# A change to a kernel

A Trainium2 kernel in raw Bass. Each change is traced through the code before it is run; then its result is given, and at the end why.

## The inputs

From the reference program:

~~~python
D_MODEL = 1024
BATCH = 1
SEQ = 2048
DEPTH = 1
DEC_BATCH = 8
DEC_SEQ = 4
PAST_LEN = 16384
PAGE_SIZE = 128
MIX_W = D_MODEL
H_GLA = 4
DV_GLA = MIX_W // 2 // H_GLA
DK_GLA = DV_GLA // 2
GLA_RANK = 16
GLA_TAU = 16.0
H_GDN = 4
DK_GDN = MIX_W // 2 // H_GDN
DV_GDN = DK_GDN
GDN_CONV_W = 4
D_FF = ((8 * D_MODEL // 3) + 127) // 128 * 128
FFN_CONV_W = 3
CHUNK = 32
EPS = 1e-6
GLA_QK = H_GLA * DK_GLA
GLA_V = H_GLA * DV_GLA
GDN_QK = H_GDN * DK_GDN
GDN_V = H_GDN * DV_GDN
GDN_CONV_C = 2 * GDN_QK + GDN_V
IN_SIZES = [GLA_QK, GLA_QK, GLA_V, GLA_V, GLA_RANK, GDN_CONV_C, GDN_V, H_GDN, H_GDN]
N_IN = sum(IN_SIZES)
IN_IDX = list(np.cumsum(IN_SIZES)[:-1].tolist())
kernel_name = "hymba_gla_gdn_convffn_step"
_drawn_inputs = setup_inputs
def setup_inputs(seed: int = 0) -> dict:
    key = jax.random.key(seed)
    ks = jax.random.split(key, 24)
    nrm = jax.random.normal
    f32 = jnp.float32
    dt_min, dt_max = 0.001, 0.1
    dt0 = jnp.exp(jax.random.uniform(ks[13], (DEPTH, H_GDN), f32) * (np.log(dt_max) - np.log(dt_min)) + np.log(dt_min))
    return {
        "x_prompt": nrm(ks[0], (BATCH, SEQ, D_MODEL), f32),
        "x_sample": nrm(ks[1], (DEC_BATCH, DEC_SEQ, D_MODEL), f32),
        "state_gla": 0.3 * nrm(ks[2], (DEPTH, DEC_BATCH, H_GLA, DK_GLA, DV_GLA), f32),
        "state_gdn": 0.1 * nrm(ks[3], (DEPTH, DEC_BATCH, H_GDN, DK_GDN, DV_GDN), f32),
        "state_gdn_conv": nrm(ks[4], (DEPTH, DEC_BATCH, GDN_CONV_W - 1, GDN_CONV_C), f32),
        "state_ffn_conv": nrm(ks[5], (DEPTH, DEC_BATCH, FFN_CONV_W - 1, 2 * D_FF), f32),
        "norm1_g": 1.0 + 0.02 * nrm(ks[6], (DEPTH, D_MODEL), f32),
        "w_in": nrm(ks[7], (DEPTH, D_MODEL, N_IN), f32) * D_MODEL ** -0.5,
        "gla_w_a2": nrm(ks[8], (DEPTH, GLA_RANK, GLA_QK), f32) * GLA_RANK ** -0.5,
        "gla_b_a": 0.1 * nrm(ks[9], (DEPTH, GLA_QK), f32),
        "gla_norm_g": 1.0 + 0.02 * nrm(ks[10], (DEPTH, DV_GLA), f32),
        "gdn_conv_w": nrm(ks[11], (DEPTH, GDN_CONV_W, GDN_CONV_C), f32) * GDN_CONV_W ** -0.5,
        "gdn_a_log": jnp.log(jax.random.uniform(ks[12], (DEPTH, H_GDN), f32, 1.0, 16.0)),
        "gdn_dt_bias": dt0 + jnp.log(-jnp.expm1(-dt0)),
        "gdn_norm_g": 1.0 + 0.02 * nrm(ks[14], (DEPTH, DV_GDN), f32),
        "w_out": nrm(ks[15], (DEPTH, MIX_W, D_MODEL), f32) * MIX_W ** -0.5,
        "norm2_g": 1.0 + 0.02 * nrm(ks[16], (DEPTH, D_MODEL), f32),
        "w_up": nrm(ks[17], (DEPTH, D_MODEL, 2 * D_FF), f32) * D_MODEL ** -0.5,
        "ffn_conv_w": nrm(ks[18], (DEPTH, FFN_CONV_W, 2 * D_FF), f32) * FFN_CONV_W ** -0.5,
        "w_down": nrm(ks[19], (DEPTH, D_FF, D_MODEL), f32) * D_FF ** -0.5,
        "norm_f_g": 1.0 + 0.02 * nrm(ks[20], (D_MODEL,), f32),
    }
def setup_inputs(seed=0):
    import zlib
    import numpy as np
    out = dict(_drawn_inputs(seed))
    spreads = {}
    factors = {'gla_norm_g': 6.229, 'gdn_norm_g': 7.196, 'norm2_g': 2.864, 'norm_f_g': 2.95}
    for name, (base, spread) in spreads.items():
        noise = np.random.default_rng([zlib.crc32(name.encode()), seed]).standard_normal(out[name].shape)
        drawn = base * np.exp(spread * noise) if base else spread * noise
        out[name] = __import__('jax').numpy.asarray(drawn.astype(out[name].dtype))
    for name, factor in factors.items():
        out[name] = (out[name] * factor).astype(out[name].dtype)
    return out
~~~

## The kernel

This version passes the check below. Parts that the changes do not touch are left out, as marked.

~~~python
import math
from contextlib import ExitStack
import concourse.bass as bass
from concourse import mybir
F32 = mybir.dt.float32
I32 = mybir.dt.int32
ALU = mybir.AluOpType
ACT = mybir.ActivationFunctionType
AX_X = mybir.AxisListType.X
D = 1024
T = 2048
NB, TS = 8, 4
S = NB * TS
C = 128
TILES = T // C
KT = D // C
H = 4
DKA, DV = 64, 128
RANK = 16
QKV = 3 * H * DV
CT = QKV // C
NIN = 3608
GROUPS = 8
PARTS = 4 * GROUPS
GW = NIN // GROUPS
O_QA, O_VA, O_GA, O_LOW, O_QKV, O_Z, O_BETA, O_DEC = 0, 512, 1024, 1536, 1552, 3088, 3600, 3604
EPS = 1e-6
ABS_BITS = 0x7FFFFFFF
SPANS = [64, 32, 16, 8, 4, 2, 1]
NL = len(SPANS)
SAMPLE_LEVELS = [NL - 2, NL - 1]
E_LAST, E_ZERO = NL, NL + 1
NE = NL + 2
ROUNDS = (NL + 1) // 2
# ... lines 35 to 40 left out
def mixers(nc, x_prompt, x_sample, state_gla, state_gdn, state_conv, norm1_g, w_in, w_a2, b_a,
           gla_g, conv_w, a_log, dt_bias, gdn_g, w_out, norm2_g, resid, hn_t,
           gla_p, gdn_p, conv_p, gla_s, gdn_s, conv_s):
    with ExitStack() as ctx:
        def sb(name, shape, dt=F32):
            return ctx.enter_context(nc.sbuf_tensor(name, shape, dt))
        bank = [ctx.enter_context(nc.psum_tensor(f"mixer_bank{i}", [C, 512], F32)) for i in range(8)]
        w = sb("w_in_sb", [C, KT, NIN])
        ident = sb("ident", [C, C])
        ones = sb("ones", [C, C])
        level = sb("level", [C, NL, C])
# ... lines 52 to 65 left out
        cw = sb("cw", [C, CT, 28])
        one, eps, eps4, lnq, spare = (sb(x, [C, 1]) for x in ("one", "eps", "eps4", "lnq", "spare"))
        xt = sb("xt", [C, D])
        yo = sb("yo", [C, D])
        xr = sb("xr", [C, D])
        yn = xr
        hs = yo[:, :].rearrange("p (k i) -> p k i", k=KT)
        wo = [sb(f"wo{i}", [C, 512]) for i in range(4)]
        y_ss = sb("y_ss", [C, 1])
        y_ln = sb("y_ln", [C, 1])
        y_rs = sb("y_rs", [C, 1])
# ... lines 77 to 79 left out
        hnt = sb("hnt", [C, KT, C])
        proj = sb("proj", [C, NIN])
# ... lines 82 to 92 left out
        at = sb("at", [C, 2, 2, C])
        hgla = sb("hgla", [C, H, DV])
        gate = sb("gate", [C, 2, H, DV])
# ... lines 96 to 98 left out
        cx = sb("cx", [C, CT, 3 + C])
        junk = cx[:, 0:KT, 3:3 + C]
        cv = sb("cv", [C, CT, C])
        th = sb("th", [C, CT, C])
# ... lines 103 to 110 left out
        qe_, ex_, th_ = (v[:].rearrange("p l g i -> p (l g i)") if v is not th else
# ... lines 112 to 116 left out
        kb, kh, vb = (shared(th_, i) for i in range(3))
        hgdn = sb("hgdn", [C, H, DV])
        osq = [cv[:, 8:12, :], kb]
        taps = [v.rearrange("p h v -> p (h v)") for v in (osq[0], osq[1], ug[:, :, :])]
# ... lines 121 to 127 stand in the diff
            names = " ".join("abc"[:len(dims)])
            return v.rearrange(f"p ({names}) -> p {names}", **dict(zip("abc", dims)))
        hs_gla = after_w(0, H * NB * DV, H, NB, DV)
        hs_gdn = after_w(4096, H * NB * DV, H, NB, DV)
# ... lines 132 to 140 left out
        s_w_loaded = [sem(f"w_loaded{g}") for g in range(GROUPS)]
# ... lines 142 to 157 left out
        s_proj_out = sem("proj_out")
        s_turned = sem("turned")
        s_qka_out = sem("qka_out")
        s_cx_out = sem("cx_out")
        s_low_out = sem("low_out")
        s_va_copied = sem("va_copied")
        s_gates_tanh = sem("gates_tanh")
        s_gates_silu = sem("gates_silu")
        s_gates_made = sem("gates_made")
        s_tap = sem("tap")
        s_halo_kept = sem("halo_kept")
# ... lines 169 to 187 left out
        s_at_done = sem("at_done")
        s_at_level = sem("at_level")
# ... lines 190 to 242 left out
        s_mix_turned = sem("mix_turned")
        s_mix_out = sem("mix_out")
        s_out_out = sem("out_out")
        s_wo_loaded = [sem(f"wo_loaded{i}") for i in range(4)]
        s_wo_used = sem("wo_used")
        s_xr_loaded = sem("xr_loaded")
        s_y_made = sem("y_made")
        s_y_squared = sem("y_squared")
        s_y_lned = sem("y_lned")
        s_y_rsed = sem("y_rsed")
        s_yn_made = sem("yn_made")
# ... lines 254 to 260 left out
        s_masked_k = sem("masked_k")
# ... lines 262 to 266 left out
        s_held = sem("held")
# ... lines 268 to 273 stand in the diff
        def _(sp):
            sp.dma_start(xt[:, :], x_prompt[0:C, :]).then_inc(s_x_loaded, 16)
            def w_group(g):
                cols = slice(g * GW, (g + 1) * GW)
# ... lines 278 to 282 left out
            for dst, src in ((wa2[:, :], w_a2),
# ... lines 284 to 289 left out
                sp.dma_start(dst, src, allow_slow_non_contiguous=True).then_inc(s_consts_loaded, 16)
# ... lines 291 to 300 left out
            def wo_chunks(j, last):
                for i in range(4, last):
                    sp.wait_ge(s_wo_used, 16 * j + i - 3)
                    wo_chunk(j, i)
            def out_stores(t, rows, columns, n, reload):
                sp.wait_ge(s_y_made, t)
                sp.dma_start(resid[rows, :], yo[0:n, :]).then_inc(s_resid_stored, 16)
# ... lines 308 to 310 left out
                sp.sem_inc(s_held, 1)
                sp.dma_start(hn_out[:, :, columns], hs[:, :, 0:n]).then_inc(s_hs_stored, 16)
            hn_out = hn_t.rearrange("(k p) n -> p k n", p=C)
            def reload_prompt(rows):
                return lambda: sp.dma_start(xr[:, :], x_prompt[rows, :]).then_inc(s_xr_loaded, 16)
# ... lines 316 to 334 left out
            sp.wait_ge(s_proj_out, GROUPS * TILES)
            sp.dma_start(conv_p, proj[C - 3:C, O_QKV:O_QKV + QKV]).then_inc(s_conv_stored, 16)
            wo_chunks(t - 1, 20)
            out_stores(t, slice((t - 1) * C, t * C), slice((t - 1) * C, t * C), C, reload_prompt(slice(t * C, t * C + C)))
            sp.wait_ge(s_proj_out, GROUPS * (TILES + 1))
# ... lines 340 to 370 left out
        def _(gp):
            gp.memset(ident[:, :], 0.0).then_inc(s_ident_made, 1)
# ... lines 373 to 380 left out
            gp.memset(level[:, :, :], 0.0).then_inc(s_masks_made, 1)
# ... lines 382 to 412 left out
            def add_residual(t, rows):
                gp.wait_ge(s_out_out, 2 * t)
# ... lines 415 to 426 stand in the diff
                gp.wait_ge(s_proj_out, n * GROUPS)
                gp.wait_ge(s_og_done, t)
                gp.wait_ge(s_sg_done, t)
                gp.sem_inc(s_held, 1)
                gp.tensor_copy(va[0:N, :, :], proj[0:N, O_VA:O_VA + H * DV]
                               .rearrange("p (h v) -> p h v", h=H)).then_inc(s_va_copied, 1)
                gp.wait_ge(s_gates_silu, n * 2)
                gp.wait_ge(s_masks_made, 7)
                for g in range(2):
                    x = gp.tensor_tensor(gate[0:N, g, :, :], gate[0:N, g, :, :],
                                         gains[0:N, g, :].unsqueeze(1).to_broadcast([N, H, DV]), ALU.mult)
# ... lines 438 to 440 left out
                m = incl_s if sample else incl
# ... lines 442 to 449 stand in the diff
                    x = gp.tensor_tensor(ke[:, l, :, 0:N], qka[:, 2:4, 0:N], ex[:, l, :, 0:N], ALU.mult)
                x.then_inc(s_ke_made, 1)
                gp.wait_ge(s_qe_made, 2 * n)
                for l in list(levels)[half:]:
# ... lines 454 to 466 stand in the diff
                    gp.wait_ge(s_lt_made, n)
                    gp.wait_ge(s_p_done, base + a)
                    gp.tensor_tensor(ltm[0:N, :, 0:N], lt[0:N, :, 0:N],
                                     level[0:N, l, 0:N].unsqueeze(1).to_broadcast([N, H, N]), ALU.mult)\
# ... lines 471 to 474 left out
            gp.wait_ge(s_proj_done, GROUPS * (TILES + 1))
# ... lines 476 to 478 left out
            rows = rows_s[:, :].unsqueeze(2)
            gp.wait_ge(s_proj_done, GROUPS * n)
# ... lines 481 to 483 left out
            x.then_inc(s_masked_k, 1)
            gp.wait_ge(s_kh_made, n)
            for b in range(NB):
# ... lines 487 to 493 stand in the diff
                pe.wait_ge(s_x_normed, m)
                pe.wait_ge(s_proj_out, GROUPS * (m - 1))
                for k in range(KT):
                    x = pe.transpose(heads(k // 4)[:, k % 4, 0:N], xt[0:N, k * C:(k + 1) * C],
                                     ident[0:N, 0:N])
                x.then_inc(s_hn_turned, 1)
            def project(m, part, N):
                g, quarter = divmod(part, 4)
# ... lines 502 to 515 stand in the diff
            def project_out(t, part, N, banks_free):
                e, quarter = divmod(part, 4)
# ... lines 518 to 527 stand in the diff
                for k in range(KT):
                    x = pe.transpose(heads(k // 4)[:, k % 4, 0:N], yn[0:N, k * C:(k + 1) * C],
                                     ident[0:N, 0:N])
                x.then_inc(s_y_turned, 1)
            def turn_heads(t, N):
                pe.wait_ge(s_proj_out, GROUPS * t + 4)
# ... lines 534 to 542 left out
            def mixer(t, n, sample, fill, turn_y, following):
                N = S if sample else C
                levels = list(SAMPLE_LEVELS if sample else range(NL))
                pe.wait_ge(s_proj_out, n * GROUPS - 1)
# ... lines 547 to 549 left out
                for p in range(3):
                    for g in range(4):
                        c0 = O_QKV + (4 * p + g) * C
                        x = pe.transpose(heads(3 + p)[:, g, 0:N], proj[0:N, c0:c0 + C], ident[0:N, 0:N])
                    x.then_inc(s_turned, 1)
                pe.wait_ge(s_low_out, n)
                for g in range(2):
# ... lines 557 to 569 stand in the diff
                    for h in range(H):
                        x = pe.matmul(heads(2)[:, h, 0:N], ones[0:N, :], ug[0:N, h, 0:N],
                                      start=True, stop=True)
                else:
# ... lines 574 to 580 stand in the diff
                pe.wait_ge(s_a_abs, n)
                pe.wait_ge(s_a_min, n)
                for a, l in enumerate(levels + [NL]):
                    if a // 2 * 2 <= half < a // 2 * 2 + 2 and a % 2 == 0 or a == half == 1:
# ... lines 585 to 591 stand in the diff
                        lhs = ke[p0:p0 + 64, l, h // 2, 0:N] if l < NL else qka[p0:p0 + 64, 2 + h // 2, 0:N]
                        rhs = qe[p0:p0 + 64, l, h // 2, 0:N] if l < NL else qka[p0:p0 + 64, h // 2, 0:N]
                        x = pe.matmul(heads(5 + 2 * (h % 2))[0:N, 2 * (a % 2) + h // 2, 0:N], lhs, rhs,
                                      start=True, stop=True)
                    if a % 2 or l == NL:
                        x.then_inc(s_at_done, 1)
# ... lines 598 to 617 left out
                def gla_out():
                    pe.wait_ge(s_va_copied, n)
                    pe.wait_ge(s_at_level, (NL + 1) * t + len(levels) + 1)
# ... lines 621 to 666 left out
                def turn_mixed(g):
# ... lines 668 to 672 left out
                    x.then_inc(s_mix_turned, 1)
                for a in range(len(levels)):
                    if a == 5:
                        turn_mixed(0)
                    pe.wait_ge(s_ltm_made, NL * t + a + 1)
                    pe.wait_ge(s_xi_new, (NL - 1) * t + a)
# ... lines 679 to 683 left out
                    pe.wait_ge(s_p_out, NL * t + a + 1)
                    pe.wait_ge(s_xit_new, NL * t + a)
# ... lines 686 to 721 left out
                pe.wait_ge(s_xi_new, (NL - 1) * t + len(levels) - 1)
# ... lines 723 to 744 left out
                if sample:
                    pe.wait_ge(s_masked_k, 1)
# ... lines 747 to 758 left out
                    pe.wait_ge(s_masked_k, 2)
# ... lines 760 to 772 left out
            for part in range(PARTS):
                if part % 4 == 0:
                    pe.wait_ge(s_w_loaded[part // 4], 16)
# ... lines 776 to 786 left out
            turn_heads(0, C)
# ... lines 788 to 798 stand in the diff
                    pe.wait_ge(s_proj_out, GROUPS * (t + 1) + 4)
                    y_turn(t, C)
                return turn
            def turn_last_y():
                pe.wait_ge(s_out_out, 2 * TILES)
# ... lines 804 to 816 left out
            mixer(t, t + 1, True, fills(t, None, lambda: pe.wait_ge(s_proj_out, GROUPS * (TILES + 1))),
                  turn_last_y, None)
            t = TILES + 1
            for part in range(8):
                project_out(t, part, S, lambda: pe.wait_ge(s_sd_new, TILES + 2 * H))
            pe.wait_ge(s_out_out, 2 * t)
            y_turn(t, S)
        @block.scalar
        def _(act):
            def front_norm(m, N, steps):
# ... lines 827 to 831 left out
                if 1 in steps:
                    act.wait_ge(s_x_squared, m)
                    act.activation(x_ln[0:N, :], x_ss[0:N, :], ACT.Ln, scale=1.0 / D, bias=eps[0:N, :])\
                        .then_inc(s_x_lned, 1)
                if 2 in steps:
                    act.wait_ge(s_x_lned, m)
# ... lines 838 to 849 stand in the diff
                               accum_out=y_ss[0:N, :]).then_inc(s_y_squared, 1)
            def y_log(t, N):
                act.wait_ge(s_y_squared, t)
                act.activation(y_ln[0:N, :], y_ss[0:N, :], ACT.Ln, scale=1.0 / D, bias=eps[0:N, :])\
                    .then_inc(s_y_lned, 1)
# ... lines 855 to 860 stand in the diff
                act.wait_ge(s_turned, 5 * t + 2)
                act.wait_ge(s_a_done, t)
                act.copy(lowt[:, 0:N], bank[6][0:RANK, 0:N]).then_inc(s_low_out, 1)
                act.wait_ge(s_halo_kept, t + 1)
                for p in range(3):
# ... lines 866 to 872 left out
                    x.then_inc(s_cx_out, 1)
# ... lines 874 to 880 left out
                act.activation(dexp[0:N, :], dabs[0:N, :], ACT.Exp, scale=-1.0).then_inc(s_d_exp, 1)
# ... lines 882 to 889 left out
                act.wait_ge(s_at_done, ROUNDS * t)
# ... lines 891 to 893 left out
                act.copy(qka[:, 2:4, 0:N], heads(2)[:, 2:4, 0:N]).then_inc(s_qka_out, 1)
                act.wait_ge(s_proj_out, n * GROUPS)
                act.wait_ge(s_o_gated, 2 * t)
                for g, c0 in enumerate((O_GA, O_Z)):
                    act.activation(gate[0:N, g, :, :], proj[0:N, c0:c0 + H * DV]
                                   .rearrange("p (h v) -> p h v", h=H), ACT.Tanh, scale=0.5)\
                        .then_inc(s_gates_tanh, 1)
# ... lines 901 to 908 stand in the diff
                        x = act.activation(ex[:, l, :, 0:N], ex[:, l, :, 0:N], ACT.Exp, scale=-1.0 / 16)
# ... lines 910 to 929 stand in the diff
                act.wait_ge(s_dmin_made, n)
                act.activation(dtt[0:N, :, 0:N], dtt[0:N, :, 0:N], ACT.Exp).then_inc(s_dtt_made, 1)
                fill(1)
                if out:
                    if not sample:
                        act.wait_ge(s_halo_kept, n + 1)
# ... lines 936 to 944 left out
                act.activation(th[:, 0:4, 0:N], th[:, 0:4, 0:N], ACT.Exp, scale=-0.5, bias=lnq[:, :])
                act.activation(th[:, 4:8, 0:N], th[:, 4:8, 0:N], ACT.Exp, scale=-0.5)\
# ... lines 947 to 952 stand in the diff
                act.copy(ked[0:N, :], bank[6][0:N, 256:512]).then_inc(s_ked_out, 1)
                fill(2)
# ... lines 955 to 966 left out
                act.wait_ge(s_mix_turned, 2 * t)
# ... lines 968 to 971 left out
                for g in range(4, GROUPS - 1):
                    fill(g)
                act.wait_ge(s_wt_done, n)
                act.wait_ge(s_u_done, t)
# ... lines 976 to 982 stand in the diff
                act.copy(uu[0:N, :, :], heads(2)[0:N, :, :]).then_inc(s_u_out, 1)
                keep_mixed(0)
                act.activation(spare[0:N, :], one[0:N, :], ACT.Ln)
                act.wait_ge(s_od_done, n)
# ... lines 987 to 992 stand in the diff
            act.wait_ge(s_consts_loaded, 7 * 16)
            act.activation(expa[:, :], alog[:, :], ACT.Exp).then_inc(s_expa_made, 1)
            for g in range(GROUPS):
                evacuate(1, g, C)
                if g == 1:
                    for p in range(3):
                        act.wait_ge(s_cw_turned, p + 1)
                        act.copy(cw[:, 4 * p:4 * p + 4, :], heads(5 + p)[:, :, 0:28]).then_inc(s_cw_out, 1)
            front_norm(2, C, range(3))
            def fills(n, m):
# ... lines 1003 to 1011 stand in the diff
            def last_fill(g):
# ... lines 1013 to 1022 left out
            for e in range(2):
                evacuate_out(TILES + 1, e, S)
# ... lines 1025 to 1030 stand in the diff
                dve.wait_ge(s_x_rsed, m)
                dve.tensor_scalar(xt[0:N, :], xt[0:N, :], x_rs[0:N, :], None, ALU.mult)\
                    .then_inc(s_x_normed, 1)
            def front_out(m, N):
                dve.wait_ge(s_hn_turned, m)
                dve.wait_ge(s_proj_done, GROUPS * (m - 1))
# ... lines 1037 to 1047 left out
            def mixer(t, n, sample, out, front):
                N = S if sample else C
                levels = list(SAMPLE_LEVELS if sample else range(NL))
                dve.wait_ge(s_g_made, t)
                dve.wait_ge(s_d_exp, t)
                dve.wait_ge(s_proj_out, n * GROUPS)
                dve.sem_inc(s_held, 1)
                dve.tensor_tensor(drel[0:N, :], proj[0:N, O_DEC:O_DEC + H], dtb[0:N, :], ALU.add)\
                    .then_inc(s_d_rel, 1)
# ... lines 1057 to 1066 stand in the diff
                        if sample:
                            src = cx[:, c, 0:NB * 7].rearrange("p (b i) -> p b i", b=NB)[:, :, tap:tap + TS]
                            dst = cv[:, c, 0:S].rearrange("p (b i) -> p b i", b=NB)
                        else:
                            src, dst = cx[:, c, tap:tap + C], cv[:, c, :]
                        if tap == 0:
                            x = dve.tensor_scalar(dst, src, cw[:, c, 0:1], None, ALU.mult)
                        else:
# ... lines 1075 to 1086 stand in the diff
                dve.wait_ge(s_d_sum, n)
                dve.wait_ge(s_expa_made, 1)
# ... lines 1089 to 1118 left out
                if sample:
                    for l in levels + [E_LAST, E_ZERO]:
                        x = dve.tensor_scalar(ex[:, l, :, 0:N].bitcast(I32), ex[:, l, :, 0:N].bitcast(I32),
                                              ABS_BITS, None, ALU.bitwise_and)
                else:
# ... lines 1124 to 1146 stand in the diff
                dve.tensor_scalar(hbeta[0:N, :], tbeta[0:N, :], 1.0, 0.25, ALU.add, ALU.mult)\
# ... lines 1148 to 1150 left out
                dve.tensor_copy(gcol[0:N, :], bank[6][0:N, 128:132])
                dve.tensor_copy(gend[0:N, :], bank[6][0:N, 132:136]).then_inc(s_gcol_out, 1)
                dve.wait_ge(s_gcol_out, n)
                dve.tensor_tensor(gdist[0:N, :], gend[0:N, :], gcol[0:N, :], ALU.subtract)\
# ... lines 1155 to 1162 stand in the diff
                x.then_inc(s_qe_made, 1)
                for l in levels[half:]:
# ... lines 1165 to 1170 stand in the diff
                                                 in0=th[:, 4 * p:4 * p + 4, 0:N], scalar=1.0,
                                                 in1=cv[:, 4 * p:4 * p + 4, 0:N], op0=ALU.add, op1=ALU.mult)
# ... lines 1173 to 1188 left out
                dve.tensor_tensor(dti[0:N, :, 0:N], dtt[0:N, :, 0:N],
                                  m_.unsqueeze(1).to_broadcast([N, H, N]), ALU.mult)\
                    .then_inc(s_dti_made, 1)
# ... lines 1192 to 1206 stand in the diff
                                          th[:, 4 * p:4 * p + 4, 0:N], ALU.mult)
# ... lines 1208 to 1225 left out
                dve.wait_ge(s_ltm_made, NL * t)
# ... lines 1227 to 1256 left out
                dve.tensor_reduce(o_ss[0:N, 0, :], osq[0][0:N, :, :], AX_X, ALU.add).then_inc(s_o_summed, 1)
# ... lines 1258 to 1266 left out
                for a in range(len(levels)):
                    last = a == len(levels) - 1
                    extra = NL - len(levels) if last else 0
                    dve.wait_ge(s_p_done, NL * t + a + 1)
                    if a == 0:
                        dve.wait_ge(s_x_identity, n)
                    dve.wait_ge(s_dx_done, NL * t + a)
# ... lines 1274 to 1276 left out
                    if a == 0:
                        dve.wait_ge(s_p_out, NL * t + 1)
                        dve.tensor_tensor(xi[0:N, :, 0:N], xi[0:N, :, 0:N], pp[0:N, :, 0:N], ALU.add)\
                            .then_inc(s_xi_new, 1)
                    dve.wait_ge(s_dx_done, NL * t + a + 1)
                    if a:
                        dve.wait_ge(s_xi_new, (NL - 1) * t + a)
                        dve.wait_ge(s_xit_new, NL * t + a)
# ... lines 1285 to 1299 left out
                dve.tensor_reduce(o_ss[0:N, 1, :], osq[1][0:N, :, :], AX_X, ALU.add).then_inc(s_o_summed, 1)
# ... lines 1301 to 1311 left out
                if sample:
# ... lines 1313 to 1326 left out
                    for pos in range(8):
# ... lines 1328 to 1330 left out
                        dve.tensor_tensor(hs_gla[r, h, 4 * q:4 * q + 4, :], hs_gla[r, h, 4 * q:4 * q + 4, :],
                                          heads(3 + pos % 2)[r], ALU.add).then_inc(s_sg_new, 1)
                    for pos in range(8):
                        h, q = divmod(pos, 2)
                        dve.wait_ge(s_sd_done, TILES + pos + 1)
                        dve.tensor_tensor(hs_gdn[:, h, 4 * q:4 * q + 4, :], hs_gdn[:, h, 4 * q:4 * q + 4, :],
                                          heads(pos % 2), ALU.add).then_inc(s_sd_new, 1)
# ... lines 1338 to 1343 left out
            dve.memset(cx[:, :, 0:3], 0.0).then_inc(s_halo_kept, 1)
            dve.memset(at[:, :, :], 0.0).then_inc(s_at_cleared, 1)
# ... lines 1346 to 1357 left out
            dve.tensor_copy(cx[:, :, 0:NB * 7].rearrange("p c (b i) -> p c b i", b=NB)[:, :, :, 0:3],
                            cw[:, :, 4:28].rearrange("p c (b i) -> p c b i", b=NB))\
                .then_inc(s_halo_kept, 1)
# ... lines 1361 to 1363 left out
def mlp(nc, w_up, w_down, norm_f_g, ffn_w, state_ffn, resid, hn_t, y_p, y_s, ffn_p, ffn_s):
    with ExitStack() as ctx:
        def sb(name, shape, dt=F32):
            return ctx.enter_context(nc.sbuf_tensor(name, shape, dt))
# ... lines 1368 to 1374 left out
        bank = [ctx.enter_context(nc.psum_tensor(f"mlp_bank{i}", [C, 512], F32)) for i in range(8)]
# ... lines 1376 to 1378 left out
        ident = sb("ident_mlp", [C, C])
# ... lines 1380 to 1389 left out
        cv = [sb(f"mcv{e}", [C, 512]) for e in range(2)]
        th = sb("mth", [C, 512])
# ... lines 1392 to 1398 left out
        def sem(name):
            return ctx.enter_context(nc.semaphore(name))
# ... lines 1401 to 1451 left out
        def _(sp):
            def x_blocks(ps):
                t0, G, N, _, _ = PASSES[ps]
                src = hn_t.rearrange("(k p) n -> p k n", p=C)
                if ps:
                    sp.wait_ge(s_m3, J0[ps])
                for g in range(G):
                    for half, part, slot in ((0, 0, B11), (1, 0, B21), (0, 1, T3), (1, 1, B22)):
                        c0 = t0 + 2 * N * g + N * part
                        sp.dma_start(xb[:, slot, :, g * N:(g + 1) * N],
                                     src[:, half * HK:(half + 1) * HK, c0:c0 + N]).then_inc(s_x_in[g], 16)
# ... lines 1463 to 1603 left out
        def _(act):
            def m1_out(ps, f, p, g):
                N = PASSES[ps][2]
                c0 = 2 + 2 * N * g
# ... lines 1608 to 1612 left out
                act.copy(raw[p][0][:, c0:c0 + N], run_bank[(p * ps + g) % 2][:, 0:N]).then_inc(s_m1_out, 1)
            def tanh(ps, f, g):
# ... lines 1615 to 1619 left out
                act.activation(th[:, 0:n], cv[0][:, 0:n], ACT.Tanh, scale=0.5).then_inc(s_mtanh, 1)
            def up(ps, f, p):
                _, G, N, _, _ = PASSES[ps]
                for g in range(G):
                    J = group(ps, f, g)
                    run = run_bank[(p * ps + g) % 2]
                    c0 = 2 + 2 * N * g
# ... lines 1627 to 1631 left out
                    act.copy(raw[p][0][:, c0 + N:c0 + 2 * N], run[:, 0:N]).then_inc(s_u2_out, 1)
                    act.wait_ge(s_m7, J + 1)
                    act.copy(raw[p][1][:, c0 + N:c0 + 2 * N], run[:, 0:N]).then_inc(s_u3_out, 1)
# ... lines 1635 to 1637 left out
                    act.copy(raw[p][1][:, c0:c0 + N], run[:, 0:N]).then_inc(s_c21_out, 1)
# ... lines 1639 to 1668 left out
            act.activation(f_ln[:, :], f_ss[:, :], ACT.Ln, scale=1.0 / D, bias=eps[:, :]).then_inc(s_f_sq, 1)
            act.wait_ge(s_f_sq, YT + 1)
            act.activation(f_rs[:, :], f_ln[:, :], ACT.Exp, scale=-0.5).then_inc(s_f_rsed, 1)
        @block.gpsimd
        def _(gp):
# ... lines 1674 to 1685 left out
            def weight_sums(ps, f, p):
# ... lines 1687 to 1693 left out
                gp.tensor_tensor(s[S1], a21, a22, ALU.add).then_inc(s_ws_step, 1)
# ... lines 1695 to 1699 left out
            def taps(ps, f, p):
# ... lines 1701 to 1704 left out
                gp.sem_inc(s_gp_held_mlp, 1)
# ... lines 1706 to 1762 left out
        def _(dve):
            def add(ps, f, p, g):
                N = PASSES[ps][2]
                J = group(ps, f, g)
                c0 = 2 + 2 * N * g
# ... lines 1768 to 1779 left out
            def conv(ps, f, p, g):
                _, G, N, _, _ = PASSES[ps]
                J = group(ps, f, g)
                c0 = 2 * N * g
# ... lines 1784 to 1874 left out
def hybrid_layer(nc, x_prompt, x_sample, state_gla, state_gdn, state_gdn_conv, state_ffn_conv,
# ... lines 1876 to 1879 left out
    hn_t = nc.dram_tensor("hn_t", (D, T + S), F32, kind="Internal").ap()
# ... lines 1881 to 1919 left out
~~~

## The check

Each version is built for the chip and then run in the instruction-level simulator with its race detector on. The run must end, and the outputs must be finite and agree with the reference within bounds. A version can fail by a data race, a semaphore race, a deadlock, NaN or inf, wrong values, a read of memory that it has not written, or a refusal by the build. The simulator fills memory that was never written with NaN and refuses most reads of bytes that still belong to an earlier tile.

## Change 1, to the kernel above

~~~diff
--- before.py
+++ after.py
@@ -121,7 +121,7 @@
         o_ss = sb("o_ss", [C, 2, H])
         o_lnm = sb("o_lnm", [C, 2, H])
         o_rs = sb("o_rs", [C, 2, H])
-        mixt = qe_[:, 0:2 * H * C].rearrange("p (h i) -> p h i", h=2 * H)
+        mixt = [vb, kh]
         free = w[:, :, :].rearrange("p k n -> p (k n)")
         def after_w(at_, n, *dims):
             v = free[:, at_:at_ + n]
@@ -268,6 +268,8 @@
         block = ctx.enter_context(nc.Block())
         def heads(b):
             return bank[b][:, :].rearrange("p (h i) -> p h i", h=H)
+        def ring(g):
+            return 1 if g == 0 else g % 2
         def halves(b):
             return bank[b][:, 0:2 * C].rearrange("p (g i) -> p g i", g=2)
         @block.sync
@@ -415,12 +417,6 @@
                 gp.wait_ge(s_xr_loaded, 16 * t)
                 gp.sem_inc(s_held, 1)
                 gp.tensor_tensor(yo[0:rows, :], yo[0:rows, :], xr[0:rows, :], ALU.add).then_inc(s_y_made, 1)
-            def normed_y(t, rows):
-                gp.wait_ge(s_y_rsed, t)
-                gp.wait_ge(s_y_made, t)
-                gp.sem_inc(s_held, 1)
-                gp.tensor_scalar(yn[0:rows, :], yo[0:rows, :], y_rs[0:rows, :], None, ALU.mult)\
-                    .then_inc(s_yn_made, 1)
             def mixer(t, n, sample, out):
                 N = S if sample else C
                 levels = SAMPLE_LEVELS if sample else range(NL)
@@ -442,8 +438,6 @@
                 gp.tensor_tensor(ug[0:N, :, 0:N], m[0:N, 0:N].unsqueeze(1).to_broadcast([N, H, N]),
                                  gg[0:N, :].unsqueeze(2).to_broadcast([N, H, N]), ALU.mult)\
                     .then_inc(s_ug_made, 1)
-                if out:
-                    add_residual(t, C)
                 half = (len(levels) + 1) // 2
                 gp.wait_ge(s_qe_made, 2 * t + 1)
                 for l in list(levels)[:half]:
@@ -454,13 +448,13 @@
                     gp.tensor_tensor(ke[:, l, :, 0:N], qka[:, 2:4, 0:N], ex[:, l, :, 0:N], ALU.mult)
                 gp.tensor_tensor(kl[:, :, 0:N], qka[:, 2:4, 0:N], ex[:, E_LAST, :, 0:N], ALU.mult)\
                     .then_inc(s_ke_made, 1)
+                if out:
+                    add_residual(t, C)
                 gp.wait_ge(s_at_done, ROUNDS * t + (len(levels) + 2) // 2)
                 gp.sem_inc(s_held, 1)
                 gp.tensor_copy(xi[0:N, :, 0:N], ident[0:N, 0:N].unsqueeze(1).to_broadcast([N, H, N]))
                 gp.tensor_copy(xit[0:N, :, 0:N], ident[0:N, 0:N].unsqueeze(1).to_broadcast([N, H, N]))\
                     .then_inc(s_x_identity, 1)
-                if out:
-                    normed_y(t, C)
                 inv = list(reversed(levels))
                 base = NL * t
                 for a, l in enumerate(inv):
@@ -487,7 +481,6 @@
                 x = gp.tensor_scalar(mk_gdn[0:S, b, :, :], kh[0:S, :, :], rows_s[:, b:b + 1], None, ALU.mult)
             x.then_inc(s_masked_k, 1)
             add_residual(n, S)
-            normed_y(n, S)
         @block.tensor
         def _(pe):
             def front_turn(m, N):
@@ -502,14 +495,16 @@
                 if part == 0:
                     pe.wait_ge(s_hn_out, m)
                 if quarter == 0:
-                    if g >= 2:
+                    if g in (1, 3):
+                        pe.wait_ge(s_proj_out, GROUPS * (m - 1) + g - g // 2)
+                    elif g == 2 and (not isinstance(m, int) or m >= 3):
+                        pe.wait_ge(s_out_out, 2 * m - 4)
+                    elif g >= 4:
                         pe.wait_ge(s_proj_out, GROUPS * (m - 1) + g - 1)
-                    elif not isinstance(m, int) or m >= 3:
-                        pe.wait_ge(s_out_out, 2 * m - 5 + g)
                     if g == 4 and (not isinstance(m, int) or m >= 3):
                         pe.wait_ge(s_hs_made, m - 2)
                 for k in range(quarter * KT // 4, (quarter + 1) * KT // 4):
-                    x = pe.matmul(bank[g % 2][0:N, 0:GW], hnt[:, k, 0:N], w[:, k, g * GW:(g + 1) * GW],
+                    x = pe.matmul(bank[ring(g)][0:N, 0:GW], hnt[:, k, 0:N], w[:, k, g * GW:(g + 1) * GW],
                                   start=(k == 0), stop=(k == KT - 1))
                 if quarter == 3:
                     x.then_inc(s_proj_done, 1)
@@ -518,10 +513,12 @@
                 if part == 0:
                     banks_free()
                     pe.wait_ge(s_mix_out, 2 * t)
+                if part == 4:
+                    pe.wait_ge(s_out_out, 2 * t - 1)
                 for k in range(quarter * KT // 4, (quarter + 1) * KT // 4):
                     i = 8 * e + k
                     pe.wait_ge(s_wo_loaded[i % 4], 64 * (t - 1) + 16 * (i // 4 + 1))
-                    pe.matmul(bank[e][0:N, :], mixt[:, k, 0:N], wo[i % 4][:, :],
+                    pe.matmul(bank[0][0:N, :], mixt[k // H][:, k % H, 0:N], wo[i % 4][:, :],
                               start=(k == 0), stop=(k == KT - 1)).then_inc(s_wo_used, 1)
             def y_turn(t, N):
                 pe.wait_ge(s_yn_made, t)
@@ -557,13 +554,13 @@
                     x = pe.matmul(halves(7)[:, g, 0:N], wa2[:, g * C:(g + 1) * C], lowt[:, 0:N],
                                   start=True, stop=True)
                 x.then_inc(s_a_done, 1)
-                fill(0, 4)
+                fill(0, 2)
                 pe.wait_ge(s_g_made, n)
                 pe.matmul(bank[6][0:N, 128:128 + H], (incl_s if sample else incl)[0:N, 0:N], gg[0:N, :],
                           start=True, stop=True)
                 pe.matmul(bank[6][0:N, 132:132 + H], (seq_s if sample else ones)[0:N, 0:N], gg[0:N, :],
                           start=True, stop=True).then_inc(s_gcum_done, 1)
-                fill(4, 6)
+                fill(2, 4)
                 pe.wait_ge(s_ug_made, n)
                 pe.wait_ge(s_qka_out, n)
                 if sample:
@@ -574,7 +571,7 @@
                     x = pe.matmul(bank[2][:, :], ones[:, :], ug[:, :, :].rearrange("p h i -> p (h i)"),
                                   start=True, stop=True)
                 x.then_inc(s_grow_done, 1)
-                fill(6, 14)
+                fill(4, 13)
                 half = (len(levels) + 1) // 2
                 pe.wait_ge(s_qe_made, 2 * t + 1)
                 pe.wait_ge(s_ke_made, 2 * t + 1)
@@ -585,7 +582,7 @@
                         pe.wait_ge(s_qe_made, 2 * n)
                         pe.wait_ge(s_ke_made, 2 * n)
                     if a >= 2 and a % 2 == 0:
-                        fill(*((14, 17), (17, 18), (18, 19))[a // 2 - 1])
+                        fill(11 + a, 13 + a)
                         pe.wait_ge(s_at_level, (NL + 1) * t + a)
                     for h in range(H):
                         p0 = 64 * (h % 2)
@@ -788,11 +785,11 @@
             def fills(t, m, banks_free):
                 def fill(i, j):
                     for part in range(i, j):
-                        if part < 8:
+                        if part < 16 and part % 2 == 0:
                             if t is not None:
-                                project_out(t, part, C, banks_free)
+                                project_out(t, part // 2, C, banks_free)
                         elif m is not None:
-                            project(m, part - 8, C)
+                            project(m, part // 2 if part < 16 else part - 8, C)
                 return fill
             def turn_y(t):
                 def turn():
@@ -838,12 +835,12 @@
                     act.activation(x_rs[0:N, :], x_ln[0:N, :], ACT.Exp, scale=-0.5).then_inc(s_x_rsed, 1)
             def evacuate(m, g, N):
                 act.wait_ge(s_proj_done, GROUPS * (m - 1) + g + 1)
-                act.copy(proj[0:N, g * GW:(g + 1) * GW], bank[g % 2][0:N, 0:GW]).then_inc(s_proj_out, 1)
+                act.copy(proj[0:N, g * GW:(g + 1) * GW], bank[ring(g)][0:N, 0:GW]).then_inc(s_proj_out, 1)
             def evacuate_out(t, e, N):
                 act.wait_ge(s_wo_used, 16 * (t - 1) + 8 * (e + 1))
                 if e == 0:
                     act.wait_ge(s_hs_stored, 16 * t)
-                act.copy(yo[0:N, e * 512:e * 512 + 512], bank[e][0:N, :]).then_inc(s_out_out, 1)
+                act.copy(yo[0:N, e * 512:e * 512 + 512], bank[0][0:N, :]).then_inc(s_out_out, 1)
             def y_square(t, N):
                 act.wait_ge(s_y_made, t)
                 act.activation(junk[0:N, :, :], yo[0:N, :].rearrange("p (k i) -> p k i", k=KT), ACT.Square,
@@ -855,6 +852,10 @@
             def y_root(t, N):
                 act.wait_ge(s_y_lned, t)
                 act.activation(y_rs[0:N, :], y_ln[0:N, :], ACT.Exp, scale=-0.5).then_inc(s_y_rsed, 1)
+            def y_scaled(t, N):
+                act.wait_ge(s_y_rsed, t)
+                act.wait_ge(s_y_made, t)
+                act.activation(yn[0:N, :], yo[0:N, :], ACT.Identity, scale=y_rs[0:N, :]).then_inc(s_yn_made, 1)
             def mixer(t, n, sample, out, fill, front):
                 N = S if sample else C
                 levels = list(SAMPLE_LEVELS if sample else range(NL))
@@ -901,8 +902,6 @@
                 act.wait_ge(s_betas_made, t)
                 act.activation(tbeta[0:N, :], proj[0:N, O_BETA:O_BETA + H], ACT.Tanh, scale=0.5)\
                     .then_inc(s_gates_tanh, 1)
-                if out:
-                    evacuate_out(t, 0, C)
                 act.wait_ge(s_dist_abs, n)
                 if sample:
                     for l in levels + [E_LAST, E_ZERO]:
@@ -910,20 +909,24 @@
                 else:
                     x = act.activation(ex[:, :, :, :], ex[:, :, :, :], ACT.Exp, scale=-1.0 / 16)
                 x.then_inc(s_ex_made, 1)
+                if out:
+                    evacuate_out(t, 0, C)
                 act.wait_ge(s_grow_done, n)
                 act.wait_ge(s_sd_new, t)
                 act.wait_ge(s_qg_made, t)
                 act.activation(egrow[:, :, 0:N], heads(2)[:, :, 0:N], ACT.Exp).then_inc(s_egrow_made, 1)
-                if out:
-                    evacuate_out(t, 1, C)
+                fill(0)
                 act.wait_ge(s_gdist_made, n)
                 act.wait_ge(s_beg_made, t)
                 act.wait_ge(s_kh_made, t)
                 act.activation(gdec[0:N, :], gdist[0:N, :], ACT.Exp)
                 act.activation(egcol[0:N, :], gcol[0:N, :], ACT.Exp).then_inc(s_eg_made, 1)
-                fill(0)
+                if out:
+                    evacuate_out(t, 1, C)
                 act.wait_ge(s_tap, 4 * n)
                 act.wait_ge(s_mix_turned, 2 * t)
+                if out:
+                    act.wait_ge(s_wo_used, 16 * t)
                 act.activation(th[:, :, 0:N], cv[:, :, 0:N], ACT.Tanh, scale=0.5).then_inc(s_conv_tanh, 1)
                 act.wait_ge(s_conv_silu, n)
                 act.activation(th[:, 0:8, 0:N], cv[:, 0:8, 0:N], ACT.Square).then_inc(s_conv_sq, 1)
@@ -947,6 +950,7 @@
                     .then_inc(s_norm_rs, 1)
                 if out:
                     y_root(t, C)
+                    y_scaled(t, C)
                 act.wait_ge(s_kl_turned, n)
                 if not sample:
                     act.wait_ge(s_sg_done, t)
@@ -976,7 +980,7 @@
                 act.mul(wt[:, :, 0:N], heads(5)[:, :, 0:N], -1.0).then_inc(s_wt_out, 1)
                 def keep_mixed(g):
                     act.wait_ge(s_mix_turned, 2 * t + g + 1)
-                    act.copy(mixt[:, 4 * g:4 * g + 4, 0:N], heads(7 - 2 * g)[:, :, 0:N])\
+                    act.copy(mixt[g][:, :, 0:N], heads(7 - 2 * g)[:, :, 0:N])\
                         .then_inc(s_mix_out, 1)
                 act.wait_ge(s_u_done, n)
                 act.wait_ge(s_od_done, t)
@@ -987,6 +991,8 @@
                 act.activation(osq[1][0:N, :, :], heads(3)[0:N, :, :], ACT.Square).then_inc(s_o_squared, 1)
                 inverse_rms(1, None)
                 fill(7)
+                if sample:
+                    act.wait_ge(s_masked_k, 2)
                 keep_mixed(1)
             act.wait_ge(s_at_cleared, 1)
             front_norm(1, C, range(3))
@@ -1003,9 +1009,12 @@
                 def fill(g):
                     if g == 0:
                         act.wait_ge(s_turned, 5 * n)
+                    if g == 1:
                         act.wait_ge(s_va_copied, n)
+                    if g == 2:
+                        act.wait_ge(s_gates_silu, 2 * n)
+                    if g == 7:
                         act.wait_ge(s_d_rel, n)
-                        act.wait_ge(s_gates_silu, 2 * n)
                         act.wait_ge(s_gates_tanh, 3 * n)
                     evacuate(m, g, C)
                 return fill
@@ -1025,6 +1034,7 @@
             y_square(TILES + 1, S)
             y_log(TILES + 1, S)
             y_root(TILES + 1, S)
+            y_scaled(TILES + 1, S)
         @block.vector
         def _(dve):
             def front_norm(m, N):
@@ -1057,10 +1067,17 @@
                 dve.wait_ge(s_d_rel, n)
                 dve.tensor_scalar(dabs[0:N, :].bitcast(I32), drel[0:N, :].bitcast(I32), ABS_BITS, None,
                                   ALU.bitwise_and).then_inc(s_d_abs, 1)
-                dve.wait_ge(s_cx_out, 3 * n)
-                dve.wait_ge(s_halo_kept, n + 1 if sample else n)
-                dve.wait_ge(s_mix_turned, 2 * t)
-                for tap in (0, 1):
+                def turn_levels(first, last):
+                    for a, l in list(enumerate(levels + [NL]))[first:last]:
+                        dve.wait_ge(s_at_done, ROUNDS * t + a // 2 + 1)
+                        dve.wait_ge(s_at_level, (NL + 1) * t + a)
+                        dve.sem_inc(s_held, 1)
+                        msk = (level[0:N, l, 0:N] if l < NL else ident[0:N, 0:N]).bitcast(I32)
+                        for e in range(2):
+                            x = dve.copy_predicated(at[0:N, e, :, 0:N], msk.unsqueeze(1).to_broadcast([N, 2, N]),
+                                                    heads(5 + 2 * e)[0:N, 2 * (a % 2):2 * (a % 2) + 2, 0:N])
+                        x.then_inc(s_at_level, 1)
+                def conv_tap(tap):
                     if tap:
                         dve.wait_ge(s_tap, 4 * t + tap)
                     for c in range(CT):
@@ -1075,12 +1092,10 @@
                             x = dve.scalar_tensor_tensor(out=dst, in0=src, scalar=cw[:, c, tap:tap + 1],
                                                          in1=dst, op0=ALU.mult, op1=ALU.add)
                     x.then_inc(s_tap, 1)
-                for g, c0 in enumerate((O_GA, O_Z)):
-                    dve.wait_ge(s_gates_tanh, 3 * t + g + 1)
-                    dve.scalar_tensor_tensor(out=gate[0:N, g, :, :].rearrange("p h v -> p (h v)"),
-                                             in0=gate[0:N, g, :, :].rearrange("p h v -> p (h v)"), scalar=1.0,
-                                             in1=proj[0:N, c0:c0 + H * DV], op0=ALU.add, op1=ALU.mult)\
-                        .then_inc(s_gates_silu, 1)
+                dve.wait_ge(s_cx_out, 3 * n)
+                dve.wait_ge(s_halo_kept, n + 1 if sample else n)
+                dve.wait_ge(s_mix_turned, 2 * t)
+                conv_tap(0)
                 dve.wait_ge(s_d_ln, n)
                 dve.scalar_tensor_tensor(out=drel[0:N, :], in0=drel[0:N, :], scalar=0.0, in1=dln[0:N, :],
                                          op0=ALU.max, op1=ALU.add).then_inc(s_d_sum, 1)
@@ -1124,23 +1139,13 @@
                     x = dve.tensor_scalar(ex[:, :, :, :].bitcast(I32), ex[:, :, :, :].bitcast(I32), ABS_BITS, None,
                                           ALU.bitwise_and)
                 x.then_inc(s_dist_abs, 1)
-                for tap in (2, 3):
-                    if tap:
-                        dve.wait_ge(s_tap, 4 * t + tap)
-                    for c in range(CT):
-                        if sample:
-                            src = cx[:, c, 0:NB * 7].rearrange("p (b i) -> p b i", b=NB)[:, :, tap:tap + TS]
-                            dst = cv[:, c, 0:S].rearrange("p (b i) -> p b i", b=NB)
-                        else:
-                            src, dst = cx[:, c, tap:tap + C], cv[:, c, :]
-                        if tap == 0:
-                            x = dve.tensor_scalar(dst, src, cw[:, c, 0:1], None, ALU.mult)
-                        else:
-                            x = dve.scalar_tensor_tensor(out=dst, in0=src, scalar=cw[:, c, tap:tap + 1],
-                                                         in1=dst, op0=ALU.mult, op1=ALU.add)
-                    x.then_inc(s_tap, 1)
-                if not sample:
-                    dve.tensor_copy(cx[:, :, 0:3], cx[:, :, C:C + 3]).then_inc(s_halo_kept, 1)
+                conv_tap(1)
+                for g, c0 in enumerate((O_GA, O_Z)):
+                    dve.wait_ge(s_gates_tanh, 3 * t + g + 1)
+                    dve.scalar_tensor_tensor(out=gate[0:N, g, :, :].rearrange("p h v -> p (h v)"),
+                                             in0=gate[0:N, g, :, :].rearrange("p h v -> p (h v)"), scalar=1.0,
+                                             in1=proj[0:N, c0:c0 + H * DV], op0=ALU.add, op1=ALU.mult)\
+                        .then_inc(s_gates_silu, 1)
                 dve.wait_ge(s_gates_tanh, 3 * n)
                 dve.wait_ge(s_p_out, NL * t)
                 dve.tensor_scalar(nbeta[0:N, :], tbeta[0:N, :], 1.0, -0.5, ALU.add, ALU.mult)
@@ -1155,8 +1160,6 @@
                     .then_inc(s_gdist_made, 1)
                 dve.wait_ge(s_ex_made, n)
                 dve.wait_ge(s_og_done, t)
-                if out:
-                    dve.wait_ge(s_wo_used, 16 * t)
                 half = (len(levels) + 1) // 2
                 for l in levels[:half]:
                     x = dve.tensor_tensor(qe[:, l, :, 0:N], qka[:, 0:2, 0:N], ex[:, l, :, 0:N], ALU.mult)
@@ -1165,6 +1168,14 @@
                     dve.tensor_tensor(qe[:, l, :, 0:N], qka[:, 0:2, 0:N], ex[:, l, :, 0:N], ALU.mult)
                 dve.tensor_tensor(q0[:, :, 0:N], qka[:, 0:2, 0:N], ex[:, E_ZERO, :, 0:N], ALU.mult)\
                     .then_inc(s_qe_made, 1)
+                conv_tap(2)
+                if not sample:
+                    turn_levels(0, 2)
+                conv_tap(3)
+                if not sample:
+                    dve.tensor_copy(cx[:, :, 0:3], cx[:, :, C:C + 3]).then_inc(s_halo_kept, 1)
+                if not sample:
+                    turn_levels(2, 4)
                 dve.wait_ge(s_conv_tanh, n)
                 for p in range(3):
                     x = dve.scalar_tensor_tensor(out=cv[:, 4 * p:4 * p + 4, 0:N],
@@ -1192,15 +1203,7 @@
                 if sample:
                     dve.memset(at[0:S, :, :, 0:S], 0.0).then_inc(s_at_cleared, 1)
                     dve.wait_ge(s_at_cleared, 2)
-                for a, l in enumerate(levels + [NL]):
-                    dve.wait_ge(s_at_done, ROUNDS * t + a // 2 + 1)
-                    dve.wait_ge(s_at_level, (NL + 1) * t + a)
-                    dve.sem_inc(s_held, 1)
-                    msk = (level[0:N, l, 0:N] if l < NL else ident[0:N, 0:N]).bitcast(I32)
-                    for e in range(2):
-                        x = dve.copy_predicated(at[0:N, e, :, 0:N], msk.unsqueeze(1).to_broadcast([N, 2, N]),
-                                                heads(5 + 2 * e)[0:N, 2 * (a % 2):2 * (a % 2) + 2, 0:N])
-                    x.then_inc(s_at_level, 1)
+                turn_levels(0 if sample else 4, NL + 1)
                 dve.wait_ge(s_norm_rs, n)
                 for p in range(2):
                     x = dve.tensor_tensor(cv[:, 4 * p:4 * p + 4, 0:N], cv[:, 4 * p:4 * p + 4, 0:N],
~~~

### Trace

1. Hunks in order.
 - `mixt` moves from a view of `qe_` to `[vb, kh]`, two thirds of `th`.
 - `ring(g)`: group 0 uses bank 1, other groups use g % 2.
 - GpSimd loses `normed_y`. `add_residual` moves behind the `ke` products.
 - `project` gets new bank waits. `project_out` puts both halves in bank 0, with a wait on `s_out_out` at part 4.
 - The fill ranges change, and slots below 16 alternate `project_out` and `project`.
 - ACT: evacuations follow `ring` and bank 0, `y_scaled` is new, `evacuate_out` and `fill(0)` move, and waits on `s_wo_used` before `th` and `s_masked_k` before `keep_mixed(1)` are added. The `fill` waits are spread over g = 0, 1, 2, 7.
 - DVE: taps, gate silu and mask levels are reordered. The `s_wo_used` wait before `qe` is gone.

2. Slot coverage. PE calls `fill(0,2)`, `(2,4)`, `(4,13)`; then `fill(11 + a, 13 + a)` gives (13,15), (15,17), (17,19) at a = 2, 4, 6. The old sequence also ended at 19, so the unprinted later calls join. Even slots 0..14 give project_out parts 0..7. Odd slots 1..15 give project parts 0..7. Slot 16 gives part 8. No part is lost or repeated. The sample has levels + NL = 3 items, so only a = 2 fires: (13,15) includes slot 14, the last project_out part. Its m is None, so nothing else is owed.

3. Do the banks stay safe? With m = t + 2 in steady state:
 - g=0 in bank 1: the last user could be g=7 of m-1 or `front_turn(m)`. `front_turn` waits `s_proj_out, GROUPS * (m - 1)` and part 0 waits `s_hn_out, m`, which covers both.
 - g=1 in bank 1 waits count +1, so g=0 is out.
 - g=2 in bank 0 waits `s_out_out, 2 * m - 4` = 2t, so both output halves are out.
 - g=3 waits 3 - 1 = +2, so g=1 is out.
 - g=4..7 wait +3..+6, the group two back in the same bank.
 
 Half e=1 of the output waits 2t-1, so e=0 has left bank 0. The two interleaved accumulation groups sit in banks 0 and 1, so neither one's first matmul can clear the other's written bits; the Trainium skill's PSUM page confines that clear to one bank.

4. First trips. For m=1, g=2 falls through all branches (m < 3) and waits on nothing. Bank 0 then held only the turned `hn`, covered by `s_hn_out`. The same holds for m=2, where no project_out runs. For m=3, t=1, 2m-4 = 2, the two evacuations of output 1. The initial ACT loop evacuates g=1 before it waits on `s_cw_turned`, and g=3 needs only two evacuations, as in the old formula.

5. Can ACT and PE block each other? PE waits, in order:
 - slot 0 `banks_free`, `s_mix_out`
 - slot 1 `s_hn_out, m`, moved ahead of `s_g_made`
 - - then g, ug, qka, before it issues grow
 - slot 8 out_out 2t-1, slot 9 proj_out +1
 
 `front_turn(m)` writes banks 0 and 1, so it must precede slot 0 and be read out before slot 0 writes bank 0. The hidden `banks_free` of the prompt therefore should already cover hn. Its body is not printed.
 
 ACT: ex, `evacuate_out(t, 0)` (needs slot 6), egrow (needs grow, before slot 4), `fill(0)` (needs slot 7), eg, `evacuate_out(t, 1)` (needs slot 14). Slot 8 is met by the first of these and slot 9 by `fill(0)`. Slot 14 follows a = 0, 1, which need qe and ke; neither depends on a later ACT instruction in the printed lines. Slot 16 waits 2t, after slot 14. No cycle.

6. `ug_made` now lies behind `gates_silu`, which lies behind `s_dist_abs`. Does the distance need something PE issues after `ug_made`? After it PE issues grow, fills and the level matmuls. Grow is read by ACT into `egrow`, after ex, and the levels consume ex. Part of the distance code (1089-1118) is left out; nothing printed closes a loop. The gate tanh and `tbeta` on ACT still precede the ex wait.

7. DVE and the level matmuls. `turn_levels(0, 2)` waits `ROUNDS * t + 1`, reached after slot 12, before `conv_tap(3)`. ACT waits `s_tap, 4 * n` only after both output evacuations and `fill(0)`, so PE can get there. `turn_levels(2, 4)` waits ROUNDS*t+2; PE's a=2 needs at_level 2, just given. PE at a=4 needs 4, also given. Levels 4..7 remain where the whole loop was. `at_level` values run 0..7 in order, and the sample runs slice (0, 8) of three. Overwriting `at` needs the previous `gla_out` finished: `s_og_done, t` is waited before qe. The masks reach DVE through gp's `ke_made`, PE, then `s_at_done`.

8. Taps and halo. Each tap keeps its wait `4 * t + tap`. The halo copy writes columns 0:3; tap 2 reads column 2 and is finished by the wait in tap 3, while tap 3 reads from column 3. `y_square` into `junk` still waits `s_halo_kept, n + 1` for prompt tiles. In the sample mixer ACT's own `s_tap, 4 * n` wait covers cx.

9. Could ACT overwrite live `proj` columns? GW = 451.
 - `fill(0)` covers 0..450, only q and k, closed by `s_turned, 5 * n`.
 - `fill(1)`, 451..901, adds va: `s_va_copied`.
 - `fill(2)`, 902..1352, reaches ga at 1024: `s_gates_silu, 2 * n` covers both gates, also for z in g=6.
 - `fill(7)`, 3157..3607, adds beta and decay: `s_d_rel` and the tanh count.
 
 `last_fill` is not printed. Even if it held all the old waits at g=0, DVE and gp reach those increments without needing ACT past egrow.

10. `mixt` in `th`. Readers: project_out of the next tile. The next writer of `th` is ACT's conv tanh, now behind `s_wo_used, 16 * t`; DVE's writes follow `s_conv_tanh`. When written, is `vb` dead? `keep_mixed(0)` comes after `s_u_done, n`. `osq[1]` is `kb`, the other third, so `Square` does not touch `mixt`. `kh` is written after `s_mix_turned, 2 * t + 2`; PE matmuls complete in program order, so anything PE read from `kh` before that turn is done. The position of the prompt state matmul relative to `turn_mixed(1)` is left out. In the sample gp reads `kh` into `mk_gdn`, and `s_masked_k, 2` closes that. gp reaches it without needing mix_out: `add_residual(n, S)` stands after it.

11. Removed `s_wo_used` before `qe`: what else did it order? `ex_made` n implies ACT finished tile t-1, and gcol's read of bank 6 needs gcum n from PE, which follows all of PE's t-1 work. So old users of `qe_` are finished. `mixt` itself has left.

12. `y_scaled`: it waits `s_y_rsed` and `s_y_made`. `yn` is `xr`; gp's read of xr ended at y_made. PE's earlier `yn` read precedes the xr reload that gp awaited. `hs` over `yo` follows y_turn, which waits `s_yn_made`. A per-partition scale with Identity is legal on ScalarE. It runs once per output, the last with TILES + 1, so the count matches. `add_residual` after `ke` needs out_out 2t, and PE needs ug_made and ke_made, already given; no cycle through gp.

13. Tail. project_out(TILES+1) part 4 waits out_out 2t-1; ACT's closing `for e in range(2)` supplies it after 8 chunks. SP's chunk loads depend only on `s_wo_used`. No stall.

14. Weighing: no fault was met. The riskiest access is `keep_mixed(1)` into `kh`, closed for the sample by `s_masked_k, 2` and for prompt tiles by `s_mix_turned` with PE order, if the unprinted state matmul stands before the turn. Second is the longer chain through `gates_silu`. The forecast is that it passes; the remaining doubt is a race on `kh` or a hidden wait.

Verdict before the run: it passes the check (chance of passing: 77 in 100).

### Result

The version passed the check.

## Why change 1 passed

A near version failed with a data race:

~~~text
RaceCondition: Single-core race (core 0)
WRITE(th) without proper synchronization with prior op READ(th) which is Pool instruction #425, but this WRITE is only synchronized with Pool instructions through #409.
Prior Instruction I-617 :  PL TensorScalarPtr out=[dt.float32@w_in_sb_set+16384:[[28864, 32], [1, 512]]] in=[dt.float32@th_set+512:[[1536, 32], [1, 512]], dt.float32@rows_s_set+7:[[8, 32], [1, 1]]] op0=AluOpType.mult reverse0=False op1=AluOpType.bypass reverse1=False apply_transpose=False is_tensor_scalar_addr=False is_scalar_tensor_tensor=False is_tensor_tensor_scan=False negate_second_output=False  update:S[masked_k]++1
[cut]
~~~

From that version to this one:

~~~diff
--- before.py
+++ after.py
@@ -992,4 +992,6 @@
                 inverse_rms(1, None)
                 fill(7)
+                if sample:
+                    act.wait_ge(s_masked_k, 2)
                 keep_mixed(1)
             act.wait_ge(s_at_cleared, 1)
~~~

The place most easily broken is the second half of `mixt = [vb, kh]`. In the sample mixer GpSimd reads `kh` in `gp.tensor_scalar(mk_gdn[0:S, b, :, :], kh[0:S, :, :], rows_s[:, b:b + 1], None, ALU.mult)` for eight `b`, while `keep_mixed(1)` on ScalarE now overwrites `kh`. The wait inside `keep_mixed`, `act.wait_ge(s_mix_turned, 2 * t + g + 1)`, counts TensorE turns and did not order the write behind that read.

The near version lacks only `act.wait_ge(s_masked_k, 2)` under `if sample:`. Its message names Pool #425, reading `th_set+512` with `rows_s_set+7` and raising `S[masked_k]`: the last pass, b = 7. The write to `th` was synchronized with Pool only through #409. The write instruction is cut off; it is likely the copy in `keep_mixed(1)`, since the one added wait stands just before it.

The second `x.then_inc(s_masked_k, 1)` follows the eight-pass loop, so a count of 2 puts the write behind the last read. The deciding rule comes from the code and the message; the architecture page of the Trainium skill likewise says that engines synchronize only through semaphores. The near version on a chip: not run.

The trace in hindsight. Step 10 decided it: it set GpSimd's reads of `kh` against `keep_mixed(1)`, closed them with `s_masked_k, 2`, and saw that GpSimd reaches that increment before `add_residual(n, S)`.

Step 13 is false in "SP's chunk loads depend only on `s_wo_used`". SP's queue also meets `sp.wait_ge(s_y_made, t)` in `out_stores` and `sp.wait_ge(s_proj_out, GROUPS * (TILES + 1))` before the tail. The stall it denied did not occur.

Left-out lines or a guess carried `banks_free` in step 5, part of the distance code in step 6, `last_fill` in step 9 and the prompt state matmul in step 10. The pass settles for the simulator that none of these races or hangs; for the chip it settles nothing.

To carry over. When a buffer is moved onto storage another engine reads in only one mode, such as `kh` read by GpSimd in the sample mixer, check that the new writer waits on that reader's last increment or on something ordered behind it, not just on a third engine's semaphore that does not order the write behind that read.
